# A change to a kernel

A Trainium2 kernel in raw Bass. Each change is traced through the code before it is run; then its result is given, and at the end why.

## The inputs

From the reference program:

~~~python
D_MODEL = 1024
BATCH = 1
SEQ = 256
DEPTH = 2
CTX_LEN = 256
GRID_W = 64
N_MOD = 9
D_FF = 2816
FFN_RES = 0.5
POOL_WIDTH = 256
POOL_WINDOWS = (2, 4, 8, 16)
POOL_GROUP = POOL_WIDTH // 4
DN_HEADS = 4
DN_DK = 64
DN_DV = 64
DN_CONV = 5
DN_CHUNK = 64
DN_QK = DN_HEADS * DN_DK
DN_VW = DN_HEADS * DN_DV
DN_CONV_CH = 2 * DN_QK + DN_VW
ATT_HEADS = 8
ATT_KV = 2
ATT_GROUP = ATT_HEADS // ATT_KV
ATT_HD = 64
ATT_BLOCK = 128
ROPE_BASE = 10000.0
N_BRANCH = 3
MIX_WIDTH = POOL_WIDTH + DN_VW + ATT_HEADS * ATT_HD
IN_SPLITS = (POOL_WIDTH, DN_CONV_CH, DN_VW, 4 * DN_HEADS,
             ATT_HEADS * ATT_HD, ATT_KV * ATT_HD, ATT_KV * ATT_HD, N_BRANCH * D_MODEL)
IN_COLS = POOL_WIDTH + DN_CONV_CH + DN_VW + 4 * DN_HEADS + ATT_HEADS * ATT_HD + 2 * ATT_KV * ATT_HD + N_BRANCH * D_MODEL
kernel_name = "hybrid_pool_deltanet_gqa_prefix_dit"
F32 = jnp.float32
_drawn_inputs = setup_inputs
def setup_inputs(seed: int = 0) -> dict:
    key = jax.random.key(seed)
    ks = iter(jax.random.split(key, 40))
    D = D_MODEL
    nrm = lambda shape, scale: jax.random.normal(next(ks), shape, F32) * scale
    gain = lambda shape: 1.0 + nrm(shape, 0.02)
    a_log = jnp.log(jax.random.uniform(next(ks), (DEPTH, 2, DN_HEADS), F32, 1.0, 16.0))
    dt = jnp.exp(jax.random.uniform(next(ks), (DEPTH, 2, DN_HEADS), F32, np.log(1e-3), np.log(1e-1)))
    dt_bias = dt + jnp.log(-jnp.expm1(-dt))
    w_branch = jnp.concatenate([nrm((DEPTH, POOL_WIDTH, D), POOL_WIDTH ** -0.5),
                                nrm((DEPTH, DN_VW, D), DN_VW ** -0.5),
                                nrm((DEPTH, ATT_HEADS * ATT_HD, D), (ATT_HEADS * ATT_HD) ** -0.5)], axis=1)
    return {
        "x": nrm((BATCH, SEQ, D), 1.0),
        "c": nrm((BATCH, D), 1.0),
        "ctx": nrm((BATCH, CTX_LEN, D), 1.0),
        "c_ctx": nrm((D,), 1.0),
        "w_ada": nrm((DEPTH, D, N_MOD * D), 0.5 * D ** -0.5),
        "b_ada": nrm((DEPTH, N_MOD * D), 0.02),
        "norm_ffn1": gain((DEPTH, D)),
        "w_ffn1_in": nrm((DEPTH, D, 2 * D_FF), D ** -0.5),
        "w_ffn1_out": nrm((DEPTH, D_FF, D), D_FF ** -0.5),
        "norm_mix": gain((DEPTH, D)),
        "w_in": nrm((DEPTH, D, IN_COLS), D ** -0.5),
        "pool_w": nrm((DEPTH, 4, POOL_GROUP, POOL_GROUP), POOL_GROUP ** -0.5),
        "pool_scale": gain((DEPTH, POOL_WIDTH)),
        "dn_conv": nrm((DEPTH, DN_CONV, DN_CONV_CH), DN_CONV ** -0.5),
        "dn_a_log": a_log,
        "dn_dt_bias": dt_bias,
        "dn_norm": gain((DEPTH, DN_DV)),
        "q_norm": gain((DEPTH, ATT_HD)),
        "k_norm": gain((DEPTH, ATT_HD)),
        "w_branch": w_branch,
        "w_out": nrm((DEPTH, D, D), D ** -0.5),
        "norm_ffn2": gain((DEPTH, D)),
        "w_ffn2_in": nrm((DEPTH, D, 2 * D_FF), D ** -0.5),
        "w_ffn2_out": nrm((DEPTH, D_FF, D), D_FF ** -0.5),
        "norm_final": gain((D,)),
    }
def setup_inputs(seed=0):
    import zlib
    import numpy as np
    out = dict(_drawn_inputs(seed))
    spreads = {}
    factors = {'norm_ffn1': 8.0,
     'norm_mix': 8.0,
     'pool_scale': 8.0,
     'dn_norm': 8.0,
     'q_norm': 8.0,
     'k_norm': 8.0,
     'norm_ffn2': 8.0,
     'norm_final': 2.794}
    for name, (base, spread) in spreads.items():
        noise = np.random.default_rng([zlib.crc32(name.encode()), seed]).standard_normal(out[name].shape)
        drawn = base * np.exp(spread * noise) if base else spread * noise
        out[name] = __import__('jax').numpy.asarray(drawn.astype(out[name].dtype))
    for name, factor in factors.items():
        out[name] = (out[name] * factor).astype(out[name].dtype)
    return out
~~~

## The kernel

This version passes the check below. Parts that the changes do not touch are left out, as marked.

~~~python
from contextlib import ExitStack
import numpy as np
import concourse.bass as bass
from concourse import mybir
F32 = mybir.dt.float32
F32R = mybir.dt.float32r
ACT = mybir.ActivationFunctionType
ALU = mybir.AluOpType
AXX = mybir.AxisListType.X
P = 128
D = 1024
KD = D // P
# ... lines 13 to 17 left out
KF = FF // P
# ... lines 19 to 21 left out
HD = 64
# ... lines 23 to 32 left out
FFN_BASE = (0, N_FFN + N_MIX, 2 * N_FFN + N_MIX, 3 * N_FFN + 2 * N_MIX)
MIX_BASE = (N_FFN, 3 * N_FFN + N_MIX)
# ... lines 35 to 37 left out
RING = 4
# ... lines 39 to 42 left out
ADA_REST = DEPTH * ADA - ADA_FIRST
ADA_ROUNDS = (KF + KD - 2, KF + 1, KF // 2 + 2)
ADA_BASE = (0, KF + KD - 2, 2 * KF + KD - 1)
# ... lines 46 to 52 stand in the diff
SUM_POINTS, NORM_POINTS, LAST_POINTS = 3, 9, 2
LAST_UNITS = (4, 6)
Y_ORDER = (0, 1, 4, 5, 6, 7, 2, 3)
Y_EARLY = 6
POOL_POINTS = (4, 2)
QKV_TILES = (2, 3, 4, 5, 0, 1)
PREP_POINTS = 8
SCAN_UNITS = ((1, 2, 0, 2, 0, 2, 0), (2, 3, 2, 3, 0, 3, 0))
SCAN_POINTS = len(SCAN_UNITS[0])
DELTA_POINTS = PREP_POINTS + 1 + SCAN_POINTS
NORM_ORDER = (4, 5, 6, 7, 8, 0, 1, 2, 3)
def gate_plan(l):
    units = [KD] * SUM_POINTS + [2] * NORM_POINTS + [2] * POOL_POINTS[l] + [(1, 2)[l]] * NAT[l]
# ... lines 66 to 72 stand in the diff
    if p < 0 or p + 1 >= len(gate_plan(l)):
        return range(0)
    return range(gate_plan(l)[p] // KD, gate_plan(l)[p + 1] // KD)
def pool_point(l, i):
    return SUM_POINTS + NORM_POINTS + i
def head_point(l, n):
    return pool_point(l, POOL_POINTS[l]) + n
def delta_point(l, w, i):
# ... lines 81 to 91 stand in the diff
        def sb(name, shape, dt=F32, at=ctx):
            return at.enter_context(nc.sbuf_tensor(name, shape, dt))
        def sem(name):
            return ctx.enter_context(nc.semaphore(name))
        class Signal:
            def __init__(self, name, *per_layer):
                self.sem = sem(name)
                self.before = [sum(per_layer[:i]) for i in range(len(per_layer))]
            def at(self, layer, n):
                return self.before[layer] + n
# ... lines 102 to 118 left out
        masks = sb("masks", [P, N_CONST - N_KEEP])
        gate_sums = nc.dram_tensor("gate_sums", (DEPTH, N_GATE, P, TOK), F32, kind="Internal")
        ones = sb("ones", [P, P])
# ... lines 122 to 132 left out
        ident = consts[:, C_ID:C_ID + P]
        swap = consts[:, C_SWAP:C_SWAP + P]
        head_ones = consts[:, C_HEADS:C_HEADS + P]
        cos = masks[:, C_COS - N_KEEP:C_COS - N_KEEP + LAT]
# ... lines 137 to 144 stand in the diff
            return masks[:, C_LV - N_KEEP + (2 * i + d) * 64:C_LV - N_KEEP + (2 * i + d + 1) * 64]
        with ExitStack() as s:
            ada_first = sb("ada_first", [P, ADA_FIRST, KD * P], at=s)
# ... lines 148 to 174 left out
        amT = sb("amT", [P, 16, P], at=s)
        tm = sb("tm", [P, 16, P], at=s)
# ... lines 177 to 197 left out
        um = sb("um", [P, 16, P], at=s)
        xm = sb("xm", [P, 16, HD], at=s)
        vd_nat = sb("vd_nat", [P, TT, 2 * P], at=s)
        y = sb("y", [P, KD, TOK], at=s)
# ... lines 202 to 207 stand in the diff
        ps = ctx.enter_context(nc.psum_tensor("ps", [P, 8, 512], F32))
        mod_ps = ps[:, 7, 0:2 * DEPTH * ADA].rearrange("p (t s) -> p t s", s=2)
        s_const = sem("const_loaded")
        s_gain = sem("final_gain_loaded")
        s_first = [sem(f"ada_first_loaded{i}") for i in range(4)]
        s_raw = [sem(f"raw_loaded{i}") for i in range(RING)]
# ... lines 214 to 302 left out
        edn = Signal("e_used", 8, 8)
        qdd = Signal("q_decayed", 8, 4)
# ... lines 305 to 315 stand in the diff
        tup = Signal("t_updated", 4 * NL, 4 * NL)
        trp = Signal("t_transposed", 4 * NL, 4 * NL)
        upd = Signal("u_updated", 4 * NL, 4 * NL)
# ... lines 319 to 354 left out
        def part(s, p=0):
# ... lines 356 to 392 left out
        def _(sp):
# ... lines 394 to 397 left out
            def load(j, b, src, cols=KD * P, wait=True):
                if wait:
                    sp.wait_ge(s_pe, b - RING + 1)
                sp.dma_start(raw[:, j, 0:cols], src).then_inc(s_raw[j], 16)
            def ffn(f):
                b0 = FFN_BASE[f]
                def up(it, wait=True):
                    for j in range(4):
                        load(j, b0 + 4 * it + j, a["w_up"][f, 4 * it + j], wait=wait)
# ... lines 407 to 413 left out
            def mix(l):
                b0, no = MIX_BASE[l], (TOK, LAT)[l]
# ... lines 416 to 418 left out
                def gates(i):
                    for j in range(2):
                        sp.wait_ge(s_gst[j], 16 * (N_GATE // 2 * l + (3 * i + 4 - j) // 2))
                    if i >= 4:
                        sp.wait_ge(mg.sem, mg.at(l, i - 3))
                    sp.dma_start(gate_in[:, i % 4, :, 0:no],
                                 gate_sums[l, 3 * i:3 * i + 3, :, 0:no].rearrange("g p n -> p g n")
                                 ).then_inc(s_gld[i % 4], 16)
# ... lines 427 to 430 left out
                sp.dma_start(masks[:, :], a["consts"][:, N_KEEP:N_CONST]).then_inc(s_mask, 16)
# ... lines 432 to 442 left out
                sp.wait_ge(s_pe, b0 + BRANCH_BLOCK)
# ... lines 444 to 460 left out
        def _(pool):
            pool.memset(ones[:, :], 1.0).then_inc(s_set, 1)
# ... lines 463 to 465 left out
            def link(ins):
                chain[0] += 1
                ins.then_inc(s_pool, 1)
                pool.wait_ge(s_pool, chain[0])
# ... lines 470 to 498 left out
            def load_c(f):
                if f:
                    pool.wait_ge(*tile_ready(2, KD - 1))
                pool.dma_start(c_wide[:, :, :], a["c_rows"].rearrange("(o s) n -> o s n", o=1)
                               .to_broadcast([P, 2, D])).then_inc(s_wide, 16)
# ... lines 504 to 508 left out
            def mixer_pool(l):
                for w in range(2):
                    if w:
# ... lines 512 to 523 stand in the diff
                    for d in range(2):
                        for e in range(2):
                            h = 2 * w + e
                            last = pool.tensor_tensor(
                                ke[:, 8 * d + e:8 * d + 8:2, :], k_nat[:, :, h * HD:(h + 1) * HD],
                                g_exp[:, d, :, h:h + 1].to_broadcast([P, TT, HD]), ALU.mult)
                    last.then_inc(keg.sem, 1)
                    for t in range(3):
                        if t == 2:
                            pool.wait_ge(su.sem, su.at(l, 3 * w + 1))
                        elif w:
# ... lines 535 to 537 left out
                        for d in range(2):
                            tt = scan_tile(d, t)
                            last = pool.tensor_tensor(
# ... lines 541 to 544 left out
                        last.then_inc(kds.sem, 1)
# ... lines 546 to 568 left out
        def _(act):
            chain = [0]
            def link(ins):
                chain[0] += 1
                ins.then_inc(s_act, 1)
                act.wait_ge(s_act, chain[0])
# ... lines 575 to 580 left out
            act.dma_start(consts[:, :], a["consts"][:, 0:N_KEEP]).then_inc(s_const, 16)
# ... lines 582 to 590 left out
            def landed(j, base, it=0):
                act.wait_ge(s_raw[j], 16 * (base // RING + 1) + 16 * it)
            def norm(s, l, which, n):
# ... lines 594 to 603 left out
                act.wait_ge(s_sum, part(s) + 1)
                act.activation(rms[:, 0:n // P], ps[:, 6, 0:n // P], ACT.Sqrt, bias=eps_col[:, 0:1],
                               scale=1.0 / D).then_inc(s_rt, 1)
# ... lines 607 to 612 left out
                for k in range(KD):
                    act.wait_ge(s_t, KD * part(s) + k + 1)
# ... lines 615 to 618 left out
                    if k >= 2:
                        act.wait_ge(s_h, KD * part(s) + k - 1)
                    for i, cols in halves(n):
                        last = act.activation(buf_b[:, k % 2, cols], buf_a[:, k % 2, cols], ACT.Identity,
# ... lines 623 to 628 left out
            def split_norm(s, l, which):
# ... lines 630 to 637 left out
                def root(p):
                    t = part_tiles(s, p, TOK)
                    act.wait_ge(s_sum, part(s, p) + 1)
                    act.activation(rms[:, t], ps[:, 6 + p, t], ACT.Sqrt, bias=eps_col[:, 0:1],
                                   scale=1.0 / D).then_inc(s_rt, 1)
# ... lines 643 to 676 left out
            def ffn(f):
                n = n_tok(f)
                b0, p0 = FFN_BASE[f], f * KF
# ... lines 680 to 717 left out
            def mixer_act(l):
                b0, no = MIX_BASE[l], (TOK, LAT)[l]
# ... lines 720 to 770 left out
                def gate_sum(g):
                    act.wait_ge(s_pe, b0 + GATE_BLOCK + g + 1)
# ... lines 773 to 775 left out
                def gates(p):
                    for g in gates_finished(l, p):
                        gate_sum(g)
                        block(GATE_BLOCK + g + 3)
# ... lines 780 to 821 left out
                for s in range(no // LAT):
# ... lines 823 to 827 left out
                    for t in range(2):
                        last = act.activation(y[:, t, s * LAT:(s + 1) * LAT], ps[:, 5, t * LAT:(t + 1) * LAT],
                                              ACT.Copy, scale=vecs[:, l, V_PS + t:V_PS + t + 1])
                    last.then_inc(pl4.sem, 1)
# ... lines 832 to 858 left out
                act.wait_ge(gend.sem, gend.at(l, 1))
                act.activation(g_end[:, :, :, :], g_end[:, :, :, :], ACT.Exp)
                act.activation(g_state[:, :, :, :], g_state[:, :, :, :], ACT.Exp).then_inc(gendx.sem, 1)
                for w in range(2):
                    for i in range(4):
# ... lines 864 to 868 left out
                        gates(delta_point(l, w, 2 * i))
                        act.wait_ge(rowd.sem, rowd.at(l, n + 1))
                        act.activation(em[:, i % 2, :, :], em[:, i % 2, :, :], ACT.Exp).then_inc(eax.sem, 1)
                        gates(delta_point(l, w, 2 * i + 1))
                    late = gates_finished(l, delta_point(l, w, PREP_POINTS))
                    for g in late[:-1]:
                        gate_sum(g)
                        block(GATE_BLOCK + g + 3)
                    for g in late[-1:]:
# ... lines 878 to 884 stand in the diff
                        block(GATE_BLOCK + g + 3)
                    for i, b in enumerate(LEVELS):
                        for d in range(2):
                            n = 2 * NL * w + 2 * i + d
# ... lines 889 to 896 stand in the diff
                    for d in range(2):
                        act.wait_ge(wps.sem, wps.at(l, 2 * w + d + 1))
                        act.activation(wT[:, d, :, :], ps[:, 2 + d, :].rearrange("p (t n) -> p t n", t=TT),
                                       ACT.Copy).then_inc(wte.sem, 1)
                    for m in range(SCAN_POINTS):
                        gates(delta_point(l, w, PREP_POINTS + 1 + m))
# ... lines 903 to 907 left out
                gates(delta_point(l, 2, 0))
# ... lines 909 to 940 left out
        def _(vec):
            chain = [0]
            def link(ins):
                chain[0] += 1
                ins.then_inc(s_vec, 1)
                vec.wait_ge(s_vec, chain[0])
            def modulations(l, g0, g1):
                vec.wait_ge(s_const, 48)
                t0, t1 = g0 * KD, g1 * KD
# ... lines 950 to 975 left out
            def norm(s, n, final=False):
# ... lines 977 to 983 left out
                vec.wait_ge(s_rt, part(s) + 1)
# ... lines 985 to 988 left out
                vec.wait_ge(s_bc, part(s) + 1)
                def scaled(k):
                    if k >= 2:
                        vec.wait_ge(s_fin if final else s_hhi, (0 if final else KD * part(s)) + k - 1)
                    vec.tensor_tensor(buf_a[:, k % 2, 0:n], x[:, k, 0:n], ps[:, 6, 0:n], ALU.mult).then_inc(s_t, 1)
                scaled(0)
                for k in range(KD):
                    if k + 1 < KD:
                        scaled(k + 1)
                    if not final:
                        vec.wait_ge(s_hhi, KD * part(s) + k + 1)
# ... lines 1000 to 1003 left out
            def split_norm(s):
# ... lines 1005 to 1010 left out
                def add(p, k):
# ... lines 1012 to 1074 left out
            def lower(j, b, cols=KD * P):
                vec.wait_ge(s_hi, b + 1)
                vec.tensor_tensor(w_lo[:, j % RING, 0:cols], raw[:, j, 0:cols],
                                  w_hi[:, j % RING, 0:cols].bitcast(F32), ALU.subtract).then_inc(s_lo, 1)
# ... lines 1079 to 1171 left out
            def mixer_vec(l):
                b0, no = MIX_BASE[l], (TOK, LAT)[l]
# ... lines 1174 to 1178 left out
                def convolve(j):
# ... lines 1180 to 1184 left out
                    for i in range(TAPS):
# ... lines 1186 to 1192 left out
                        else:
                            vec.scalar_tensor_tensor(dst, src, w, dst, ALU.mult, ALU.add).then_inc(cnv.sem, 1)
                def gates(p):
                    for g in gates_finished(l, p - 1):
                        lower((g + 3) % RING, b0 + GATE_BLOCK + g + 3)
                for n in range(N_PROJ + 3):
                    if n >= RING:
                        lower(n % RING, b0 + n)
                    if n == 8:
# ... lines 1202 to 1206 left out
                        vec.tensor_tensor(gdt[:, :, :], ba[:, :, 8:16],
                                          ba_rows[:, 0:8].rearrange("p (o n) -> p o n", o=1)
                                          .to_broadcast([P, TT, 8]), ALU.add).then_inc(gab.sem, 1)
                    if 0 <= n - 2 < 6:
                        convolve(n - 2)
                def normed(i, j):
# ... lines 1213 to 1222 left out
                    vec.scalar_tensor_tensor(dst, dst, f, ps[:, spread_bank(j), 0:n], ALU.mult,
                                             ALU.mult).then_inc(hn.sem, 1)
                def inverse_roots(part):
                    vec.wait_ge(hrt.sem, hrt.at(l, part + 1))
                    end = root_cols(l, (8, 10)[part]) + 2 * norm_tok(l, (8, 10)[part]) // P
                    vec.reciprocal(inv[:, 0:end], rms[:, 0:end]).then_inc(hin.sem, 1)
                def rope(i):
# ... lines 1230 to 1236 left out
                    vec.tensor_tensor(dst, rms[:, 0:LAT], rms[:, LAT:TOK], ALU.add).then_inc(rop.sem, 1)
# ... lines 1238 to 1252 left out
                vec.scalar_tensor_tensor(gdt[:, :, :], gdt[:, :, :], -1.0,
                                         neg_a[:, :].rearrange("p (o n) -> p o n", o=1).to_broadcast([P, TT, 8]),
                                         ALU.mult, ALU.mult).then_inc(gdy.sem, 1)
# ... lines 1256 to 1258 left out
                def maximum(n):
# ... lines 1260 to 1262 left out
                    vec.tensor_scalar(stat[:, n % 2, 1:2], stat[:, n % 2, 0:1], -(HD ** -0.5), None,
                                      ALU.mult).then_inc(nmx.sem, 1)
# ... lines 1265 to 1268 left out
                for n in range(N + 2):
                    if 1 <= n <= N:
                        m = n - 1
                        keys = slice(0, TOK) if m < 16 else slice(LAT, TOK)
                        vec.wait_ge(exq.sem, exq.at(l, m + 1))
                        link(vec.reciprocal(stat[:, m % 2, 3:4], stat[:, m % 2, 2:3]))
                        vec.tensor_scalar(prob[:, m % 2, keys], prob[:, m % 2, keys], stat[:, m % 2, 3:4], None,
                                          ALU.mult).then_inc(prb.sem, 1)
                    if n < N:
                        maximum(n)
                    if n >= 2:
                        m = n - 2
                        rows, t, cols = head_of(m)
                        vec.wait_ge(att.sem, att.at(l, m + 1))
# ... lines 1283 to 1290 stand in the diff
                vec.wait_ge(gct.sem, gct.at(l, 1))
                totals = ps[:, 5, 32:64].rearrange("p (d t h) -> p d t h", d=2, t=TT)
                vec.tensor_tensor(g_end[:, :, :, :], totals, g_cum[:, :, :, :], ALU.subtract)
                for e in range(2):
                    r = slice(e * HD, (e + 1) * HD)
                    last = vec.tensor_copy(g_state[r, :, :, :],
                                           totals[r, :, :, e:4:2].rearrange("p d t w -> p w d t"))
                last.then_inc(gend.sem, 1)
                def decay_queries(w, i):
                    d, cols = i // 2, slice(i % 2 * 2 * P, (i % 2 + 1) * 2 * P)
                    for e in range(2):
                        r = slice(e * HD, (e + 1) * HD)
                        last = vec.tensor_tensor(
                            q_dec[r, d, cols].rearrange("p (t n) -> p t n", t=2),
                            qkvT[r, w, cols].rearrange("p (t n) -> p t n", t=2),
                            decay_rows(i)[r, e:4:2, :], ALU.mult)
                    last.then_inc(qdd.sem, 1)
# ... lines 1308 to 1312 left out
                for w in range(2):
                    if w:
                        vec.wait_ge(op.sem, op.at(l, outputs(l, 0, 3)))
                    for i in range(4):
                        n, d, t0 = 4 * w + i, i // 2, 2 * (i % 2)
# ... lines 1318 to 1320 left out
                        if i >= 2:
                            vec.wait_ge(edn.sem, edn.at(l, n - 1))
                        for q in range(4):
                            g = g_cum[:, d, t0 + q // 2, 2 * w + q % 2:2 * w + q % 2 + 1]
                            last = vec.scalar_tensor_tensor(em[:, i % 2, q, :], rows4[:, q, :], g, mask_min(d),
                                                            ALU.subtract, ALU.min)
                        last.then_inc(rowd.sem, 1)
                        cols = slice(t0 * P, (t0 + 2) * P)
# ... lines 1329 to 1331 left out
                        qk = ps[:, 0:2, cols].rearrange("p e (t n) -> p t e n", t=2)
                        q0 = 8 * d + 4 * (i % 2)
                        for q in range(4):
                            bcol = d * 4 + 2 * w + q % 2
                            last = vec.scalar_tensor_tensor(
                                amT[:, q0 + q, :], ps[:, 4 + q % 2, (t0 + q // 2) * P:(t0 + q // 2 + 1) * P], beta[:, t0 + q // 2, bcol:bcol + 1],
                                em[:, i % 2, q, :], ALU.mult, ALU.mult)
                        if l == 0 or i % 2 == 0:
                            link(last)
                            last = vec.tensor_tensor(
# ... lines 1342 to 1361 stand in the diff
                            vec.wait_ge(xps.sem, xps.at(l, n + 1))
                            vec.tensor_tensor(
# ... lines 1364 to 1379 stand in the diff
                        vec.tensor_tensor(
                            ub[:, 8 * d:8 * d + 8, :].rearrange("p (t e) n -> p t e n", e=2),
                            ps[:, d, :].rearrange("p (t e n) -> p t e n", t=TT, e=2),
                            bt.rearrange("p t (e o) -> p t e o", o=1).to_broadcast([P, TT, 2, HD]),
                            ALU.mult).then_inc(ube.sem, 1)
                    for t in range(4):
                        if t:
                            vec.wait_ge(ws.sem, ws.at(l, 3 * w + t))
                            for d in range(2):
                                tt = scan_tile(d, t)
                                for e in range(2):
                                    col = 4 * d + 2 * w + e
                                    last = vec.scalar_tensor_tensor(
# ... lines 1393 to 1395 left out
                            last.then_inc(vn.sem, 1)
                        if t < 3:
# ... lines 1398 to 1400 left out
                            if t == 0:
                                last = vec.tensor_copy(state[:, 1, :, :], made)
                            else:
                                vec.wait_ge(st.sem, st.at(l, 3 * w + t))
                                for d in range(2):
                                    tt = scan_tile(d, t)
                                    last = vec.scalar_tensor_tensor(
                                        state[:, (t + 1) % 2, d, :], state[:, t % 2, d, :],
                                        g_state[:, w, d, tt:tt + 1], made[:, d, :], ALU.mult, ALU.add)
                            last.then_inc(st.sem, 1)
                        if l == 0 or t >= 2:
                            vec.wait_ge(op.sem, op.at(l, outputs(l, w, t)))
                            for d in range(2):
# ... lines 1414 to 1416 left out
                                if t % 2 == 0:
                                    last = vec.tensor_copy(dst, src)
                                else:
                                    last = vec.tensor_tensor(dst, dst, src, ALU.add)
                            last.then_inc(oe.sem, 1)
                            if t % 2 == 0:
                                vec.wait_ge(oe.sem, oe.at(l, outputs(l, w, t)))
                        for m in ((0,), (1, 2), (3, 4), (5, 6))[t]:
                            gates(delta_point(l, w, PREP_POINTS + 1 + m))
                        if w:
                            y_lower(t)
                y_lower(4)
                y_lower(5)
                gates(delta_point(l, 2, 0))
                inverse_roots(1)
                gates(delta_point(l, 2, 1))
# ... lines 1433 to 1435 left out
                for i in range(2):
                    last = vec.tensor_tensor(y[:, 2 + i, 0:no], y[:, 2 + i, 0:no], oT[:, i, 0:no], ALU.mult)
                last.then_inc(ydn.sem, 1)
# ... lines 1439 to 1442 left out
                for i in range(KD):
# ... lines 1444 to 1448 left out
                    vec.tensor_tensor(buf_b[:, 0, 0:no], rms[:, 0:no], g[:, 2], ALU.add).then_inc(mg.sem, 1)
# ... lines 1450 to 1483 left out
        def _(pe):
# ... lines 1485 to 1499 left out
            def norm(s, n):
# ... lines 1501 to 1506 left out
                pe.wait_ge(s_acc, part(s) + 1)
                pe.wait_ge(s_sq, part(s) + 1)
                for t in range(n // P):
                    cols = slice(t * P, (t + 1) * P)
# ... lines 1511 to 1515 left out
                pe.wait_ge(s_inv, part(s) + 1)
# ... lines 1517 to 1520 left out
            def part_sums(s, p):
                t = part_tiles(s, p, TOK)
                pe.wait_ge(s_acc, part(s, p) + 1)
                pe.wait_ge(s_sq, part(s, p) + 1)
                for t in range(t.start, t.stop):
                    cols = slice(t * P, (t + 1) * P)
# ... lines 1527 to 1529 left out
            def part_spread(s, p):
                t = part_tiles(s, p, TOK)
                pe.wait_ge(s_inv, part(s, p) + 1)
# ... lines 1533 to 1586 left out
            def ffn(f):
                n, s = n_tok(f), FFN_STAGE[f]
                b0, p0 = FFN_BASE[f], f * KF
# ... lines 1590 to 1647 left out
            def mixer_pe(l):
# ... lines 1649 to 1683 left out
                def gates(p):
                    plan = gate_plan(l)
                    for c in range(plan[p], plan[p + 1]):
                        g, k = divmod(c, KD)
                        b = b0 + GATE_BLOCK + g
                        if k == 0:
                            pe.wait_ge(s_lo, b + 1)
                            if g >= 2:
                                pe.wait_ge(gev.sem, gev.at(l, g - 1))
                            else:
                                pe.wait_ge(bae.sem, bae.at(l, 1))
                        ins = products(ps[:, 6 + g % 2, 0:no], h_hi, h_lo, g, k, k, no, k == 0, k == KD - 1)
                        if k == KD - 1:
                            ins.then_inc(s_pe, 1)
# ... lines 1698 to 1753 left out
                def scores(n):
                    rows, t, cols = head_of(n)
# ... lines 1756 to 1808 left out
                for w in range(2):
                    for i in range(4):
                        n, d, t0 = 4 * w + i, i // 2, 2 * (i % 2)
# ... lines 1812 to 1814 left out
                        for q in range(4):
                            col = 4 * d + 2 * w + q % 2
                            ins = pe.matmul(ps[:, 2 + i % 2, q * P:(q + 1) * P],
# ... lines 1818 to 1866 stand in the diff
                            n = 2 * NL * w + 2 * i + d
# ... lines 1868 to 1880 stand in the diff
                    for d in range(2):
# ... lines 1882 to 1888 stand in the diff
                        return vnew[:, d, e, :] if t else ub[:, 8 * d + 2 * scan_tile(d, 0) + e, :]
                    for t in range(4):
                        if t:
                            pe.wait_ge(wte.sem, wte.at(l, 2 * w + 2))
                            pe.wait_ge(st.sem, st.at(l, 3 * w + t))
                            for d in range(2):
                                for e in range(2):
                                    r = slice(e * HD, (e + 1) * HD)
# ... lines 1897 to 1996 left out
def constants():
    i = np.arange(P)
    c = np.zeros((P, N_CONST), np.float32)
    c[:, C_ID:C_ID + P] = np.eye(P)
    even = i[::2]
    c[even + 1, C_SWAP + even] = -1.0
    c[even, C_SWAP + even + 1] = 1.0
# ... lines 2004 to 2011 stand in the diff
    for n, b in enumerate(LEVELS):
        for d in range(2):
            second = i[:, None] % (2 * b) >= b
            inside = (i[:, None] // (2 * b) == j[None, :] // b) & (second if d == 0 else ~second)
            at = C_LV + (2 * n + d) * 64
            c[:, at:at + 64] = inside
    n_freq = HD // 4
    inv = (np.float32(10000.0) ** (-np.arange(n_freq, dtype=np.float32) / np.float32(n_freq))).astype(np.float32)
    t = np.arange(LAT)
    ang = np.concatenate([(t // GRID_W).astype(np.float32)[:, None] * inv, (t % GRID_W).astype(np.float32)[:, None] * inv], 1)
    ang = ang.astype(np.float64)[:, (i % HD) // 2].T
# ... lines 2023 to 2030 left out
def lay_out(v):
# ... lines 2032 to 2049 left out
    proj, bas, gate, merge, outs, vec, pw, rows = [], [], [], [], [], [], [], []
    for l in range(DEPTH):
# ... lines 2052 to 2063 left out
        cols = [chan(v["b_ada"][l][None])[:, 0], chan(v["norm_ffn1"][l][None])[:, 0],
# ... lines 2065 to 2089 left out
~~~

## The check

Each version is built for the chip and then run in the instruction-level simulator with its race detector on. The run must end, and the outputs must be finite and agree with the reference within bounds. A version can fail by a data race, a semaphore race, a deadlock, NaN or inf, wrong values, a read of memory that it has not written, or a refusal by the build. The simulator fills memory that was never written with NaN and refuses most reads of bytes that still belong to an earlier tile. The race detector takes semaphore waits and drains, with what follows from them, as order. Queue order serves between TensorE's matmuls and transposes, except in the row-tile case below; on another engine it does not order a compute instruction's write after an earlier compute instruction's read, whatever the distance. It also counts as data races, when nothing orders them, two engines on one PSUM bank and 32-partition quadrant, reads included; two matmuls from different row tiles of one tiling mode into one bank and quadrant; and two Pool instructions in which different Q7 cores both read or both write the same 16 partitions, the cores being counted from each operand's start partition. A wait on an engine's compute instruction covers its earlier compute instructions. Most reads of SBUF or PSUM bytes last written under another tensor's name are refused, padding included.

## Change 1, to the kernel above

~~~diff
--- before.py
+++ after.py
@@ -46,7 +46,10 @@
 assert 2 * sum(ADA_ROUNDS) == ADA_REST
 V_ADA, V_N1, V_NM, V_N2, V_PS, V_CONV, V_DN, V_QN, V_KN = 0, 72, 80, 88, 96, 98, 128, 129, 130
 N_VEC = 131
-LEVELS = (2, 4, 8, 16, 32, 64)
+LEVELS = (16, 32, 64)
+SUB = LEVELS[0]
+QUAD = 2 * SUB
+PREP_UNITS = 3
 NAT = (4 * QH, 2 * QH)
 N_GATE = 3 * KD
 GATE_BLOCK, BRANCH_BLOCK = N_PROJ, N_PROJ + N_GATE
@@ -66,7 +69,7 @@
     rest = N_GATE * KD - sum(units) - sum(LAST_UNITS) - 2 * sum(SCAN_UNITS[l])
     for w in range(2):
         n = rest * (w + 1) // 2 - rest * w // 2
-        units += [4] * PREP_POINTS + [n - 4 * PREP_POINTS] + list(SCAN_UNITS[l])
+        units += [PREP_UNITS] * PREP_POINTS + [n - PREP_UNITS * PREP_POINTS] + list(SCAN_UNITS[l])
     units += LAST_UNITS
     return [sum(units[:i]) for i in range(len(units) + 1)]
 def gates_finished(l, p):
@@ -81,11 +84,14 @@
     return head_point(l, NAT[l]) + w * DELTA_POINTS + i
 C_ID, C_SWAP, C_HEADS = 0, 128, 256
 N_KEEP = 384
-C_TRI, C_M1, C_LV = N_KEEP, N_KEEP + 256, N_KEEP + 512
+C_TRI, C_LV = N_KEEP, N_KEEP + 256
 C_COS = C_LV + len(LEVELS) * 2 * 64
 C_SIN = C_COS + LAT
 C_MIN = C_SIN + LAT
-N_CONST = C_MIN + 2 * P
+C_LOW = C_MIN + 2 * P
+C_HALF = C_LOW + 2 * SUB * SUB
+N_CONST = N_KEEP + 2 * D
+assert C_HALF + 2 <= N_CONST
 NEVER = -1.0e4
 def build_program(nc, a):
     with ExitStack() as ctx:
@@ -137,8 +143,9 @@
         sin = masks[:, C_SIN - N_KEEP:C_SIN - N_KEEP + LAT]
         def tri(d):
             return masks[:, d * P:(d + 1) * P]
-        def mask_one(d):
-            return masks[:, (2 + d) * P:(3 + d) * P]
+        low_mask = masks[:, C_LOW - N_KEEP:C_HALF - N_KEEP]
+        def half_minus(h):
+            return masks[:, C_HALF - N_KEEP + h:C_HALF - N_KEEP + h + 1]
         def mask_min(d):
             return masks[:, C_MIN - N_KEEP + d * P:C_MIN - N_KEEP + (d + 1) * P]
         def mask_level(i, d):
@@ -202,6 +209,12 @@
         s.close()
         oT = qkvT[:, 4:6, :]
         ke = xm
+        sub = xm[:, :, :].rearrange("p q n -> p (q n)")
+        sub_raw, sub_sum, sub_t = sub[:, 0:512], sub[:, 512:768], sub[:, 768:1024]
+        def t_mat(d):
+            return um[:, 8:16, :] if d else tm[:, 0:8, :]
+        def u_mat(d):
+            return tm[:, 8:16, :] if d else um[:, 0:8, :]
         eg_late = wT[:, :, :, :]
         ub = em[:, :, :, :].rearrange("p a q (b n) -> p (a q b) n", b=2)
         kd = eg[:, :, :, :].rearrange("p a q n -> p a (q n)")[:, :, 0:4 * HD].rearrange("p a (q n) -> p a q n", q=4)
@@ -305,11 +318,11 @@
         gram = Signal("grams_ready", 4, 4)
         gend = Signal("g_end_ready", 1, 1)
         gendx = Signal("g_end_exp", 1, 1)
-        uid = Signal("u_identity_ready", 2, 2)
-        u1 = Signal("u_first_ready", 4, 4)
+        zro = Signal("t_zeroed", 2, 2)
+        low = Signal("t_sub_blocks_ready", 2, 2)
         NL = len(LEVELS)
-        tr0 = Signal("t_first_ready", 4, 4)
-        tr0e = Signal("t_first_taken", 4, 4)
+        tr0 = Signal("t_sub_blocks_turned", 4, 4)
+        tr0e = Signal("t_sub_blocks_taken", 4, 4)
         xps = Signal("x_made", 4 * NL, 4 * NL)
         xmk = Signal("x_masked", 4 * NL, 4 * NL)
         yps = Signal("y_made", 4 * NL, 4 * NL)
@@ -512,12 +525,7 @@
                         pool.wait_ge(wps.sem, wps.at(l, 2))
                     else:
                         pool.wait_ge(gct.sem, gct.at(l, 1))
-                    for d in range(2):
-                        same = um[:, 8 * d:8 * d + 8, :].rearrange("p q (i c) -> p q i c", c=2)[:, :, :, d]
-                        last = pool.tensor_copy(
-                            same, ident.rearrange("p (o i c) -> p o i c", o=1, c=2)[:, :, :, d]
-                            .to_broadcast([P, 8, P // 2]))
-                    last.then_inc(uid.sem, 1)
+                    pool.memset(tm[:, :, :], 0.0).then_inc(zro.sem, 1)
                     pool.wait_ge(gex.sem, gex.at(l, 1))
                     pool.wait_ge(nte.sem, nte.at(l, 4))
                     pool.wait_ge(yps.sem, yps.at(l, 2 * NL * (w + 1)))
@@ -878,7 +886,7 @@
                         gate_sum(g)
                     for d in range(2):
                         act.wait_ge(tr0.sem, tr0.at(l, 2 * w + d + 1))
-                        act.activation(tm[:, 8 * d:8 * d + 8, :],
+                        act.activation(um[:, 8 * d:8 * d + 8, :],
                                        ps[:, 2 + 2 * d:4 + 2 * d, :].rearrange("p b (q n) -> p (b q) n", q=4),
                                        ACT.Copy).then_inc(tr0e.sem, 1)
                     for g in late[-1:]:
@@ -889,8 +897,7 @@
                             act.wait_ge(trp.sem, trp.at(l, n + 1))
                             new = slice(b * (1 - d), b * (2 - d))
                             for m in range(2):
-                                q = 8 * d + 4 * m
-                                u = um[:, q:q + 4, :].rearrange("p q (i c) -> p q i c", c=2 * b)
+                                u = u_mat(d)[:, 4 * m:4 * m + 4, :].rearrange("p q (i c) -> p q i c", c=2 * b)
                                 v = ps[:, 2 + 2 * d + m, :].rearrange("p (q i c) -> p q i c", q=4, c=2 * b)
                                 last = act.activation(u[:, :, :, new], v[:, :, :, new], ACT.Copy)
                             last.then_inc(upd.sem, 1)
@@ -1283,8 +1290,35 @@
                         vec.tensor_copy(y[rows, 4 + t, cols], ps[rows, 4 + m % 2, 0:P]).then_inc(ate.sem, 1)
                     if n < N:
                         gates(head_point(l, n))
-                def first_column(z, d):
-                    return z.rearrange("p q (i c) -> p q i c", c=2)[:, :, :, 1 - d]
+                def sub_blocks(w):
+                    for q in range(P // QUAD):
+                        r = slice(q * QUAD, (q + 1) * QUAD)
+                        last = vec.transpose(sub_raw[r, :].rearrange("p (i t h) -> p i t h", t=16, h=2),
+                                             amT[r, :, r].rearrange("p t (h i) -> p i t h", h=2))
+                    link(last)
+                    raws = sub_raw.rearrange("p (i h j) -> p i h j", i=SUB, h=2)
+                    sums = sub_sum.rearrange("p (i j) -> p i j", i=SUB)
+                    t = sub_t.rearrange("p (i j) -> p i j", i=SUB)
+                    link(vec.tensor_scalar(sums, raws[:, :, 0, :], half_minus(0), None, ALU.mult))
+                    link(vec.scalar_tensor_tensor(sums, raws[:, :, 1, :], half_minus(1), sums, ALU.mult, ALU.add))
+                    link(vec.tensor_tensor(t, sums, sub_sum.rearrange("p (i j) -> p j i", i=SUB), ALU.add))
+                    link(vec.tensor_copy(sub_t[:, 0:SUB * SUB:SUB + 1], ones[:, 0:SUB]))
+                    for j in range(1, SUB - 1):
+                        size = [P, SUB - 1 - j, j]
+                        part = sub_sum[:, 0:size[1] * j].rearrange("p (i c) -> p i c", c=j)
+                        link(vec.tensor_tensor(part, t[:, j + 1:SUB, j:j + 1].to_broadcast(size),
+                                               t[:, j:j + 1, 0:j].to_broadcast(size), ALU.mult))
+                        link(vec.tensor_tensor(t[:, j + 1:SUB, 0:j], t[:, j + 1:SUB, 0:j], part, ALU.add))
+                    link(vec.tensor_tensor(
+                        sub_raw.rearrange("p (x h i) -> p x h i", x=SUB, h=2),
+                        sub_t.rearrange("p (i o x) -> p x o i", i=SUB, o=1).to_broadcast([P, SUB, 2, SUB]),
+                        low_mask.rearrange("p (x h i) -> p x h i", x=SUB, h=2), ALU.mult))
+                    vec.wait_ge(zro.sem, zro.at(l, w + 1))
+                    for q in range(P // QUAD):
+                        r = slice(q * QUAD, (q + 1) * QUAD)
+                        last = vec.transpose(tm[r, :, r].rearrange("p t (h x) -> p x t h", h=2),
+                                             sub_raw[r, :].rearrange("p (x t h) -> p x t h", t=16, h=2))
+                    last.then_inc(low.sem, 1)
                 vec.wait_ge(gcp.sem, gcp.at(l, 1))
                 vec.tensor_copy(g_cum[:, :, :, :], ps[:, 5, 0:2 * TT * 4].rearrange("p (d t h) -> p d t h", d=2, t=TT)
                                 ).then_inc(gct.sem, 1)
@@ -1342,20 +1376,12 @@
                                 qkm[:, q0:q0 + 4, :].rearrange("p (t e) n -> p t e n", e=2), qk,
                                 em[:, i % 2, :, :].rearrange("p (t e) n -> p t e n", e=2), ALU.mult)
                         last.then_inc(edn.sem, 1)
-                        if i % 2:
-                            u, off = first_column(um[:, 8 * d:8 * d + 8, :], d), (P, 8, P // 2)
-                            vec.wait_ge(edn.sem, edn.at(l, n + 1))
-                            link(vec.tensor_tensor(
-                                u, first_column(amT[:, 8 * d:8 * d + 8, :], d),
-                                first_column(mask_one(d).rearrange("p (o n) -> p o n", o=1), d).to_broadcast(off),
-                                ALU.mult))
-                            vec.wait_ge(uid.sem, uid.at(l, w + 1))
-                            vec.tensor_tensor(
-                                u, u, first_column(ident.rearrange("p (o n) -> p o n", o=1), d).to_broadcast(off),
-                                ALU.add).then_inc(u1.sem, 1)
                         for m in range(2):
                             gates(delta_point(l, w, 2 * i + m))
-                    gates(delta_point(l, w, PREP_POINTS))
+                    vec.wait_ge(edn.sem, edn.at(l, 4 * w + 4))
+                    sub_blocks(w)
+                    late = [GATE_BLOCK + g + 3 for g in gates_finished(l, delta_point(l, w, PREP_POINTS))]
+                    assert len(late) <= 3
                     for i, b in enumerate(LEVELS):
                         for d in range(2):
                             n = 2 * NL * w + 2 * i + d
@@ -1364,16 +1390,21 @@
                                 xm[:, 8 * d:8 * d + 8, :], ps[:, d, :].rearrange("p (q n) -> p q n", q=8),
                                 mask_level(i, d).rearrange("p (o n) -> p o n", o=1).to_broadcast([P, 8, 64]),
                                 ALU.mult).then_inc(xmk.sem, 1)
+                        for n in late[2 * i:2 * i + 1]:
+                            lower(n % RING, b0 + n)
                         for d in range(2):
                             n = 2 * NL * w + 2 * i + d
                             vec.wait_ge(yps.sem, yps.at(l, n + 1))
                             vec.wait_ge(tr0e.sem, tr0e.at(l, 2 * w + d + 1))
                             old = slice(b * d, b * (d + 1))
-                            t = tm[:, 8 * d:8 * d + 8, :].rearrange("p q (i c) -> p q i c", c=2 * b)[:, :, :, old]
+                            t = t_mat(d).rearrange("p q (i c) -> p q i c", c=2 * b)[:, :, :, old]
                             v = ps[:, d, :].rearrange("p (q i c) -> p q i c", q=8, c=b)
                             vec.tensor_tensor(t, t, v, ALU.subtract).then_inc(tup.sem, 1)
-                        if i < 4 and (l == 0 or i % 2 == 0):
-                            decay_queries(w, i)
+                        for n in late[2 * i + 1:2 * i + 2]:
+                            lower(n % RING, b0 + n)
+                        for j in ((0, 1), (2, 3), ())[i]:
+                            if l == 0 or j % 2 == 0:
+                                decay_queries(w, j)
                     for d in range(2):
                         vec.wait_ge(ups.sem, ups.at(l, 2 * w + d + 1))
                         bt = beta[:, :, 4 * d + 2 * w:4 * d + 2 * w + 2]
@@ -1818,49 +1849,52 @@
                                             gdt[:, t0 + q // 2, col:col + 1].to_broadcast([P, P]), tri(d),
                                             start=True, stop=True)
                         ins.then_inc(row.sem, 1)
-                        gates(delta_point(l, w, 2 * i))
-                        if i < 2:
-                            if n == 0:
-                                pe.wait_ge(gend.sem, gend.at(l, 1))
+                        if n == 0:
+                            pe.wait_ge(gend.sem, gend.at(l, 1))
+                        for t in ((0, 2) if i == 0 else ()):
                             for q in range(4):
                                 r = slice((q % 2) * HD, (q % 2 + 1) * HD)
-                                cols = slice((t0 + q // 2) * P, (t0 + q // 2 + 1) * P)
+                                cols = slice((t + q // 2) * P, (t + q // 2 + 1) * P)
                                 ins = pe.matmul(ps[:, 4 + q % 2, cols], qkvT[r, 2 + w, cols], qkvT[r, 2 + w, cols],
                                                 start=True, stop=True)
-                                if l == 0 or t0 == 0:
+                                if l == 0 or t == 0:
                                     ins = pe.matmul(ps[:, q % 2, cols], qkvT[r, 2 + w, cols], qkvT[r, w, cols],
                                                     start=True, stop=True)
                             ins.then_inc(gram.sem, 1)
+                        gates(delta_point(l, w, 2 * i))
                         gates(delta_point(l, w, 2 * i + 1))
                     gates(delta_point(l, w, PREP_POINTS))
                     pe.wait_ge(ega.sem, ega.at(l, decays(l, 4 * w + 3)))
                     pe.wait_ge(rowd.sem, rowd.at(l, 4 * w + 4))
-                    for d in range(2):
-                        pe.wait_ge(u1.sem, u1.at(l, 2 * w + d + 1))
+                    pe.wait_ge(low.sem, low.at(l, w + 1))
+                    def columns(i, d):
+                        b = LEVELS[i]
                         for q in range(8):
-                            ins = pe.transpose(ps[:, 2 + 2 * d + q // 4, (q % 4) * P:(q % 4 + 1) * P],
-                                               um[:, 8 * d + q, :], ident)
-                        ins.then_inc(tr0.sem, 1)
+                            t = t_mat(d)[:, q, :].rearrange("p (i c) -> p i c", c=2 * b)[:, :, b * d:b * (d + 1)]
+                            ins = pe.matmul(ps[:, d, q * HD:(q + 1) * HD].rearrange("p (i c) -> p i c", c=b),
+                                            amT[:, 8 * d + q, :], t, start=True, stop=True)
+                        ins.then_inc(xps.sem, 1)
                     for i, b in enumerate(LEVELS):
                         for d in range(2):
-                            n = 2 * NL * w + 2 * i + d
                             if i:
-                                pe.wait_ge(tup.sem, tup.at(l, n - 1))
-                            else:
-                                pe.wait_ge(tr0e.sem, tr0e.at(l, 2 * w + d + 1))
-                            old = slice(b * d, b * (d + 1))
-                            for q in range(8):
-                                t = tm[:, 8 * d + q, :].rearrange("p (i c) -> p i c", c=2 * b)[:, :, old]
-                                ins = pe.matmul(ps[:, d, q * HD:(q + 1) * HD].rearrange("p (i c) -> p i c", c=b),
-                                                amT[:, 8 * d + q, :], t, start=True, stop=True)
-                            ins.then_inc(xps.sem, 1)
+                                pe.wait_ge(tup.sem, tup.at(l, 2 * NL * w + 2 * i + d - 1))
+                            elif d:
+                                for j in range(2):
+                                    for q in range(8):
+                                        ins = pe.transpose(ps[:, 2 + 2 * j + q // 4, (q % 4) * P:(q % 4 + 1) * P],
+                                                           tm[:, 8 * j + q, :], ident)
+                                    ins.then_inc(tr0.sem, 1)
+                                pe.wait_ge(tr0e.sem, tr0e.at(l, 2 * w + 2))
+                            columns(i, d)
                         for d in range(2):
                             n = 2 * NL * w + 2 * i + d
                             pe.wait_ge(xmk.sem, xmk.at(l, n + 1))
                             if i:
                                 pe.wait_ge(upd.sem, upd.at(l, n - 1))
+                            else:
+                                pe.wait_ge(tr0e.sem, tr0e.at(l, 2 * w + d + 1))
                             for q in range(8):
-                                ins = pe.matmul(ps[:, d, q * HD:(q + 1) * HD], um[:, 8 * d + q, :],
+                                ins = pe.matmul(ps[:, d, q * HD:(q + 1) * HD], u_mat(d)[:, q, :],
                                                 xm[:, 8 * d + q, :], start=True, stop=True)
                             ins.then_inc(yps.sem, 1)
                         for d in range(2):
@@ -1868,13 +1902,13 @@
                             pe.wait_ge(tup.sem, tup.at(l, n + 1))
                             for q in range(8):
                                 ins = pe.transpose(ps[:, 2 + 2 * d + q // 4, (q % 4) * P:(q % 4 + 1) * P],
-                                                   tm[:, 8 * d + q, :], ident)
+                                                   t_mat(d)[:, q, :], ident)
                             ins.then_inc(trp.sem, 1)
                     for d in range(2):
                         pe.wait_ge(upd.sem, upd.at(l, 2 * NL * w + 2 * NL - 1 + d))
                         for q in range(8):
                             h = 2 * w + q % 2
-                            ins = pe.matmul(ps[:, d, q * HD:(q + 1) * HD], um[:, 8 * d + q, :],
+                            ins = pe.matmul(ps[:, d, q * HD:(q + 1) * HD], u_mat(d)[:, q, :],
                                             vd_nat[:, q // 2, h * HD:(h + 1) * HD], start=True, stop=True)
                         ins.then_inc(ups.sem, 1)
                     pe.wait_ge(keg.sem, keg.at(l, w + 1))
@@ -1882,7 +1916,7 @@
                         for q in range(8):
                             r = slice((q % 2) * HD, (q % 2 + 1) * HD)
                             ins = pe.matmul(ps[r, 2 + d, (q // 2) * P:(q // 2 + 1) * P], ke[:, 8 * d + q, :],
-                                            um[:, 8 * d + q, :], start=True, stop=True)
+                                            u_mat(d)[:, q, :], start=True, stop=True)
                         ins.then_inc(wps.sem, 1)
                     pe.wait_ge(ube.sem, ube.at(l, 2 * w + 2))
                     def new_values(t, d, e):
@@ -2004,8 +2038,11 @@
     c[:, C_HEADS:C_HEADS + P] = (i[:, None] // HD == i[None, :] // HD)
     c[:, C_TRI:C_TRI + P] = i[:, None] <= i[None, :]
     c[:, C_TRI + P:C_TRI + 2 * P] = i[:, None] >= i[None, :]
-    c[even, C_M1 + even + 1] = -1.0
-    c[even + 1, C_M1 + P + even] = -1.0
+    for h in range(2):
+        c[:, C_HALF + h] = -1.0 * (i % 2 == h)
+    s = np.arange(SUB)
+    low = (i[:, None, None, None] % 2 == np.arange(2)[None, None, :, None]) & (s[None, None, None, :] >= s[None, :, None, None])
+    c[:, C_LOW:C_HALF] = low.reshape(P, -1)
     c[:, C_MIN:C_MIN + P] = np.where(i[:, None] <= i[None, :], 0.0, NEVER)
     c[:, C_MIN + P:C_MIN + 2 * P] = np.where(i[:, None] >= i[None, :], 0.0, NEVER)
     j = np.arange(64)
~~~

### Trace

1. The hunks, in order.
- `LEVELS` becomes (16, 32, 64), so NL = 3; `SUB` = 16, `QUAD` = 32, `PREP_UNITS` = 3.
- `gate_plan`: prep points carry 3 units, and the point `PREP_POINTS` takes the rest.
- Constants: `C_M1` goes; `C_LOW` (512 columns) and `C_HALF` (2) come; `N_CONST` = `N_KEEP` + 2048, which sizes `masks`.
- `low_mask` and `half_minus` replace `mask_one`.
- `sub_raw`, `sub_sum`, `sub_t` are views of `xm`; `t_mat`, `u_mat` split `tm` and `um`.
- Signals `zro`, `low` (2 a layer) replace `uid`, `u1`.
- Pool: memset of all `tm`, incrementing `zro`.
- ScalarE: banks 2..5 are copied into `um`; updates go to `u_mat(d)`.
- VectorE: `sub_blocks` (reads `amT`, writes `xm`, `tm`); the u1 block and one `gates` call go; `late` lowers; `decay_queries` is rescheduled.
- TensorE: all grams at i == 0 (banks 0, 1, 4, 5); `columns`; first transposes (banks 2..5) move inside level 0.
- `constants()` fills `C_HALF` and `C_LOW`.

2. Constants. C_LV = 640, C_COS = 640 + 384 = 1024, C_SIN = 1280, C_MIN = 1536, C_LOW = 1792, C_HALF = 2304. The assert holds: 2306 ≤ 2432. The old `masks` width was 512 + 768 + 512 + 256 = 2048, so it is unchanged. `xm` has 16 × 64 = 1024 columns, and 512 + 256 + 256 fills it.

3. Gate plan. There are 192 units. Taking QH = 4 (left out; the `m < 16` split agrees): layer 0 units are 24 + 18 + 8 + 16 = 66, rest = 192 − 66 − 10 − 14 = 102, n = 51, point 8 = 51 − 24 = 27. For w = 0 it spans 90..117, gates 11..13; for w = 1, 148..175, gates 18..20. Layer 1: 62 units, rest = 94, n = 47, point 8 = 23; spans 86..109 (10..12) and 146..169 (18..20). `len(late)` is 3 each time and the assert holds.

4. Does every `lower` still run once? `gates(p)` on VectorE lowers for `gates_finished(l, p - 1)`. The removed `gates(delta_point(l, w, PREP_POINTS))` lowered for point 7 of the wave. `late` covers point 8, and the scan call `gates(PREP_POINTS + 1 + 0)` also covers point 8. Point 7 spans: layer 0, 87..90 gives range(10, 11), so gate 10 ends there. Going by the printed diff, block GATE_BLOCK + 13 is not lowered at that place, while 14, 15, 16 are lowered through `late` and again at m = 0.

5. Following step 4, layer 0, w = 0, with B = b0 + GATE_BLOCK. After `gates(2*3 + 1)` VectorE has lowered through point 6 (84..87, none ending); point 5 (81..84) none; point 4 (78..81) ends gate 9, lowering B+12. So `s_lo` = B + 13. TensorE at point 7 finishes gate 10 and starts gate 11 at unit 88, needing `s_lo` ≥ B + 12: met. At point 8 it starts gate 12 (unit 96, needs B + 13: met), then gate 13 at unit 104: `pe.wait_ge(s_lo, b + 1)` with b = B + 13 needs B + 14.

6. What gives the next `s_lo` increment? In the old code it was `lower` of B+13 at `gates(PREP_POINTS)`, which waited only for `s_hi`. In the new code the next `lower` is `late[0]`, placed after `vec.wait_ge(xps.sem, xps.at(l, n + 1))` for both d of level 0. `sub_blocks` holds no `lower`.

7. `xps` is incremented in `columns(i, d)`, which TensorE issues after `gates(delta_point(l, w, PREP_POINTS))` in its own program. That call spans units 90..117 and contains the wait at unit 104. TensorE stops at `s_lo` ≥ B + 14; VectorE stops at `xps` ≥ 1. Each needs the other, a cycle on every schedule, provided the plan numbers hold.

8. Testing the plan numbers. `SUM_POINTS` × 8 = 24; `NORM_POINTS` × 2 = 18; `POOL_POINTS[0]` × 2 = 8; `NAT[0]` × 1 = 16 with 8 heads × 2 query tiles. QH could be checked by `keys = ... if m < 16`: scores number 16 for latent queries over all keys plus 16 for context queries, so NAT[0] = 32, NAT[1] = 16 and QH = 8. This corrects step 3.

9. Redone with QH = 8. Layer 0: 24 + 18 + 8 + 32 = 82; rest = 192 − 82 − 24 = 86; n = 43; point 8 = 19. For w = 0: point 7 spans 103..106 and ends gate 12; point 8 spans 106..125, `late` = gates 13, 14. Point 4 (94..97) ends gate 11, lowering B+14, so `s_lo` = B + 15. TensorE starts gate 13 at 104, gate 14 at 112 (needs B + 15: met), gate 15 at 120 (needs B + 16). The increment to B + 16 was the removed call's `lower` of B+15. The cycle of step 7 stands with these numbers as well.

10. Do the unprinted lines close it? The body of `gates_finished` after its signature is printed: `range(plan[p] // KD, plan[p + 1] // KD)`. VectorE's `gates` with `p - 1` is printed and unchanged. Its scan calls use `PREP_POINTS + 1 + m`, unchanged. In the prep loop `gates(delta_point(l, w, 2 * i + m))` ends at point 7, covering 6. Old code covered 7 by the removed call and 8 by m = 0, a complete sequence. Lines 1318 to 1320 and 1329 to 1331 are left out, but the diff does not touch them, and in the complete old sequence they carried no gate lowering. ScalarE cannot raise `s_lo`; only `lower` is printed incrementing it.

11. What could come earlier? Moved grams: banks 0, 1, 4, 5 are written at i == 0, after the `gend` wait for n == 0; for w = 1 the guards lie in lines left out, and that comes after the w = 0 hang. Gram writes for t = 2 go into banks 4, 5 while VectorE reads them once its gram wait passes. Those waits (lines 1329 to 1331) are left out; `gram` still counts one per t. If VectorE at i = 0 waits only for `gram` ≥ 1, its read of `ps[:, 4 + q % 2]` and of `qk` is unordered with the t = 2 matmuls into the same banks. In the old code i = 1 grams followed lines 1812 to 1814, also left out. This bank conflict is possible and would be met before the hang, but the deciding line is not printed.

12. `sub_blocks`. The transposes work on 32 × 32 blocks with 512 elements a partition, in and out on the same quadrant. `amT` is ordered by `edn` ≥ 4w + 4, every step is linked, and `tm` is written after the `zro` wait. `sub_raw` is fully written over four quadrants before its read. Whether the builder takes four-dimensional permuted transpose operands, the Trainium skill does not say. The pool writes `ke` only after `yps`, clear of the `sub` views.

13. Weighing. The missing `lower` for point 7 yields a wait cycle between TensorE (`s_lo`) and VectorE (`xps`) in layer 0, w = 0, under either value of QH, from printed lines. A PSUM bank race at the grams or a build refusal of the transposes would come earlier, but the race rests on unseen lines and the refusal on a rule that the skill does not give. The forecast is a deadlock.

Verdict before the run: it deadlocks (chance of passing: 12 in 100).

### Result

The version deadlocked.

~~~text
DeadlockException: Deadlock detected!
simulate(): machine quiescent with 24 timeline(s) still parked — deadlock:
  core 0 I-1928: parked on SemWait { wait: SyncWait { sync_type: semaphore, id: 211, ant_name: Some("t_sub_blocks_turned"), wait_mode: sem_ge_imm, wait_value: Some(1), wait_reg: None }, receive_overhead_ns: 8 }
  core 0 I-254: parked on SemWait { wait: SyncWait { sync_type: semaphore, id: 126, ant_name: Some("blocks_done"), wait_mode: sem_ge_imm, wait_value: Some(108), wait_reg: None }, receive_overhead_ns: 0 }
  core 0 I-4429: parked on SemWait { wait: SyncWait { sync_type: semaphore, id: 213, ant_name: Some("x_made"), wait_mode: sem_ge_imm, wait_value: Some(1), wait_reg: None }, receive_overhead_ns: 7 }
[cut]
~~~

## Trying a fix

Steps 4 to 9 found it: VectorE is parked on `x_made` 1, ScalarE on `t_sub_blocks_turned` 1, the loader likely on `blocks_done` 108; TensorE's line is cut. Point 7 needs its lowering back before `sub_blocks`, and the point 8 blocks that step 4 saw lowered twice must be lowered once.

~~~diff
--- before.py
+++ after.py
@@ -1379,4 +1379,5 @@
                         for m in range(2):
                             gates(delta_point(l, w, 2 * i + m))
+                    gates(delta_point(l, w, PREP_POINTS))
                     vec.wait_ge(edn.sem, edn.at(l, 4 * w + 4))
                     sub_blocks(w)
@@ -1453,5 +1454,5 @@
                             if t % 2 == 0:
                                 vec.wait_ge(oe.sem, oe.at(l, outputs(l, w, t)))
-                        for m in ((0,), (1, 2), (3, 4), (5, 6))[t]:
+                        for m in ((), (1, 2), (3, 4), (5, 6))[t]:
                             gates(delta_point(l, w, PREP_POINTS + 1 + m))
                         if w:
~~~

With QH = 8 the restored call lowers the block that gate 15 needs before VectorE waits for `x_made`. `late` then lowers point 8's two blocks, and m = 1 resumes with the first scan point, so `s_lo` counts each block once. ScalarE's casts precede both. A PSUM race at the moved grams, or wrong values from `sub_blocks`, could still have been hidden; the deadlocked run had already passed the first wave's grams, which favours a pass. Chance of passing: 80 in 100.

The patched version passed the check.

The run confirms both hunks together; neither was tested alone, and the patched version was not run on a chip. The patch cures the fault: every prep point is served again and each `late` block is lowered once. Nothing of the change is given up, and its interleaved lowerings stay in the levels. The tries' "With QH = 8" and the loader's "likely" rest on left-out lines.

## Why change 1 failed

The rule comes from the code. VectorE's `gates(p)` lowers the blocks of `gates_finished(l, p - 1)`, so through `gates` a point is served only by the call one point later. The removed call for point `PREP_POINTS` served point 7; `late` serves only point 8.

A chip would hang too: the wait cycle is in the program, and the Trainium skill, "Debugging Trainium Hangs", lists unsatisfiable semaphore waits as a cause.

The trace in hindsight. Steps 4, 6 and 7 found the cycle, and step 9 fixed its numbers.

Step 3's "QH = 4" is false: QH is 8, as step 8 corrected, though inferred since the line is left out. "`len(late)` is 3 each time" is false: it is 2 in all four waves (spans 106..125, 156..175, 102..117, 154..169). Step 4's "GATE_BLOCK + 13" should be +15. Step 5's "gate 13 at unit 104" should be gate 15 at unit 120. Step 3's unit counts, rests and spans that follow from QH = 4 are false, and so are the other numbers that steps 4 to 7 take from it: point 7 spans 103..106 and ends gate 12, `late` lowers B+16 and B+17, `s_lo` stands at B+15, the removed call lowered B+15, and TensorE's call spans 106..125 and stops at `s_lo` ≥ B+16.

The double lowering of step 4 is absent from the patched version. Steps 10 and 11 rested on left-out lines. The moved grams and the transposes of step 12 stand unchanged in the patched version, so builder and simulator accept them.

To carry over. When a change removes or moves one call of a per-point helper that works on `p - 1`, list which call serves each point, and confirm each is served exactly once. Then check that no semaphore increment is placed behind a wait that the engine needing it can satisfy only after that increment.
